# A change to a kernel

A Trainium2 kernel in raw Bass. Each change is traced through the code before it is run; then its result is given, and at the end why.

## The inputs

From the reference program:

~~~python
D_MODEL = 1024
BATCH = 1
SEQ = 256
DEPTH = 1
HEAD_DIM = 64
FOX_HEADS = 8
MOBA_HEADS = 8
FOX_WIDTH = FOX_HEADS * HEAD_DIM
MOBA_WIDTH = MOBA_HEADS * HEAD_DIM
MIX_WIDTH = FOX_WIDTH + MOBA_WIDTH
IN_WIDTH = 4 * FOX_WIDTH + FOX_HEADS + 4 * MOBA_WIDTH
FOX_Q_BLOCK = 128
MOBA_BLOCK = 256
MOBA_TOPK = 3
MOBA_Q_CHUNK = 16
RMS_EPS = 1e-6
kernel_name = "hybrid_fox_moba_block"
_drawn_inputs = setup_inputs
def setup_inputs(seed: int = 0) -> dict:
    key = jax.random.key(seed)
    kx, k1, k2, k3, k4, k5 = jax.random.split(key, 6)
    x = jax.random.normal(kx, (BATCH, SEQ, D_MODEL), jnp.float32)
    norm_pre_g = 1.0 + 0.02 * jax.random.normal(k1, (DEPTH, D_MODEL), jnp.float32)
    w_in = jax.random.normal(k2, (DEPTH, D_MODEL, IN_WIDTH), jnp.float32) * D_MODEL ** -0.5
    fox_forget_b = jax.random.uniform(k3, (DEPTH, FOX_HEADS), jnp.float32, minval=1.0, maxval=5.0)
    w_out = jax.random.normal(k4, (DEPTH, MIX_WIDTH, D_MODEL), jnp.float32) * MIX_WIDTH ** -0.5
    norm_post_g = 1.0 + 0.02 * jax.random.normal(k5, (DEPTH, D_MODEL), jnp.float32)
    return {"x": x, "norm_pre_g": norm_pre_g, "w_in": w_in, "fox_forget_b": fox_forget_b,
            "w_out": w_out, "norm_post_g": norm_post_g}
def setup_inputs(seed=0):
    import zlib
    import numpy as np
    out = dict(_drawn_inputs(seed))
    spreads = {}
    factors = {}
    for name, (base, spread) in spreads.items():
        noise = np.random.default_rng([zlib.crc32(name.encode()), seed]).standard_normal(out[name].shape)
        drawn = base * np.exp(spread * noise) if base else spread * noise
        out[name] = __import__('jax').numpy.asarray(drawn.astype(out[name].dtype))
    for name, factor in factors.items():
        out[name] = (out[name] * factor).astype(out[name].dtype)
    return out
~~~

## The kernel

This version passes the check below. Parts that the changes do not touch are left out, as marked.

~~~python
from contextlib import ExitStack
import concourse.bass as bass
from concourse import mybir
F32 = mybir.dt.float32
F32R = mybir.dt.float32r
ALU = mybir.AluOpType
ACT = mybir.ActivationFunctionType
AX_X = mybir.AxisListType.X
P = 128
SEQ = 256
D_MODEL = 1024
HEAD_DIM = 64
HEADS = 8
KT = D_MODEL // P
TT = SEQ // P
PAIRS = 2 * HEADS // 2
FOX_PAIRS = HEADS // 2
HALF = D_MODEL // 2
UNIT = 1024
V_UNITS, G_UNITS, QK_UNITS = 8, PAIRS, 2 * PAIRS
UNITS = V_UNITS + G_UNITS + QK_UNITS
QK_0 = V_UNITS + G_UNITS
RING = 4
OUT_OWN = 4
EPS = 1e-6
SCALE = HEAD_DIM ** -0.5
MASKED = -1e32
PARTS = ("hi", "lo")
X_LOADS = 4
WARM_UP = 9
N_CONST = 4
PASSES = ((0, 0), (0, 1), (1, 0))
NB = P + SEQ
def hybrid_layer(nc, xt, x, g_pre, w_units, w_f, f_bias, w_out, g_post, out):
    ctx = ExitStack()
    def sb(name, shape, dt=F32):
        return ctx.enter_context(nc.sbuf_tensor(name, shape, dt))
    def sem(name):
        return ctx.enter_context(nc.semaphore(name))
    with ctx:
        x_t = sb("x_t", [P, KT, SEQ])
        xg = [sb(f"xg_{n}", [P, KT, SEQ], F32R) for n in PARTS]
        h32 = sb("h32", [P, KT, SEQ])
        h = [sb(f"h_{n}", [P, KT, SEQ], F32R) for n in PARTS]
        squares = sb("squares", [P, KT, SEQ])
        gpre_col = sb("gpre_col", [P, KT])
        gpost_row = sb("gpost_row", [P, D_MODEL])
# ... lines 48 to 58 left out
        bias = sb("bias", [P, 2, NB])
        logits = sb("logits", [P, 2, NB])
        probs = sb("probs", [P, 2, NB])
        p_t0 = [sb(f"p_t0_{n}", [P, 2, SEQ], F32R) for n in PARTS]
        p_t1 = [sb(f"p_t1_{n}", [P, 2, P], F32R) for n in PARTS]
        gate = sb("gate", [P, PAIRS, SEQ])
        y32 = sb("y32", [P, SEQ])
        ident = sb("ident", [P, P])
        ones = sb("ones", [P, P])
        causal = sb("causal", [P, NB])
        dist = sb("dist", [P, NB])
        slope_col = sb("slope_col", [P, HEADS])
        diag = sb("diag", [P, TT, P])
        rrow = sb("rrow", [P, SEQ])
        ms = sb("ms", [P, TT])
        root = sb("root", [P, TT])
        rstd = sb("rstd", [P, TT])
        newton = sb("newton", [P, 2, TT])
        mx = sb("mx", [P, 4])
        neg_max = sb("neg_max", [P, 4])
        row_sum = sb("row_sum", [P, 4])
        row_inv = sb("row_inv", [P, 4])
        out_sq = sb("out_sq", [P, TT, 2])
        y = xg
        decay = squares
        x_nat = x_t[:, :, :].rearrange("p a b -> p (a b)").rearrange("p (t d) -> p t d", t=TT)
        fz = logits[0:HEADS, :, :].rearrange("p a n -> p (a n)").rearrange("p (a n) -> p a n", n=SEQ)
        ones_row = probs[0:HEADS, 0, 0:SEQ]
        f_neg = probs[0:HEADS, 1, 0:SEQ]
        scaled = [m[:, :, :].rearrange("p a n -> p (a n)")[:, 0:HALF] for m in (probs, logits)]
        junk = bias[:, :, :].rearrange("p a n -> p (a n)")[:, 0:HALF]
        decay_dram = nc.dram_tensor("decay_rows_scratch", (HEADS, SEQ), F32, kind="Internal").ap()
        bank = [ctx.enter_context(nc.psum_tensor(f"bank{b}", [P, HALF], F32)) for b in range(8)]
        v_banks = [[bank[2], bank[3]], [bank[4], bank[5]]]
        ssq_ps, rrow_ps, f_ps = bank[6], bank[1], bank[7]
        s0_ps = bank[2][:, 0:2 * P].rearrange("p (a n) -> p a n", a=2)
        s1_ps = bank[3][:, :].rearrange("p (a n) -> p a n", a=2)
        pt0_ps = bank[4][:, :].rearrange("p (a n) -> p a n", a=2)
        pt1_ps = bank[5][:, 0:2 * P].rearrange("p (a n) -> p a n", a=2)
        pv_ps = bank[6][:, :].rearrange("p (a n) -> p a n", a=2)
        out_groups = [(0, 0, bank[7]), (0, 1, bank[0]), (1, 0, bank[1]), (1, 1, bank[2])]
        def group_bank(t, c):
            return out_groups[2 * t + c][2]
        s_g_in, s_wf_in, s_fb_in = sem("g_pre_in"), sem("w_f_in"), sem("f_bias_in")
        s_x_in = [sem(f"x_in{c}") for c in range(X_LOADS)]
        s_gpost_in, s_xnat_in = sem("gpost_in"), sem("x_nat_in")
        s_raw_in = [sem(f"raw_in{s}") for s in range(RING)]
        s_raw_out_in = [sem(f"raw_out_in{s}") for s in range(2)]
        s_vpair_in = [sem(f"v_pair_in{s}") for s in range(2)]
        s_hi, s_lo = sem("unit_hi"), sem("unit_lo")
        s_used = sem("unit_used")
        s_ohi, s_olo = sem("out_unit_hi"), sem("out_unit_lo")
        s_pool, s_dve = sem("pool_chain"), sem("dve_chain")
        s_ones, s_const = sem("ones"), sem("constants")
        s_xghi, s_xglo = sem("xg_hi"), sem("xg_lo")
        s_table = sem("activation_table")
        s_wfg, s_f = sem("wfg_ready"), sem("f_ready")
        s_sq, s_sqsum, s_ssq = sem("squares_done"), sem("square_sums"), sem("ssq_ready")
        s_ms, s_root, s_rstd = sem("mean_square"), sem("root_ready"), sem("rstd_ready")
        s_diag, s_rbc, s_rrow = sem("diag_ready"), sem("rstd_broadcast"), sem("rrow_ready")
        s_fabs, s_fexp, s_fln = sem("f_abs"), sem("f_exp"), sem("f_ln")
# ... lines 120 to 122 left out
        s_gmul, s_gate = sem("gate_products"), sem("gates_ready")
        s_qhi, s_qlo = sem("q_hi"), sem("q_lo")
        s_khi, s_klo = sem("k_hi"), sem("k_lo")
        s_qk = sem("scores_ready")
        s_bias = sem("bias_ready")
        s_logits = sem("logits_ready")
        s_nmax = sem("neg_max_ready")
        s_exp = sem("exp_done")
        s_inv, s_norm = sem("row_inv_ready"), sem("probs_normed")
        s_pt = sem("probs_transposed")
        s_pthi, s_ptlo = sem("pt_hi"), sem("pt_lo")
        s_pv = sem("pv_ready")
        s_y, s_yhi, s_ylo = sem("y_ready"), sem("y_hi"), sem("y_lo")
        s_group = sem("out_group")
        s_osq, s_oms, s_oroot = sem("out_squares"), sem("out_mean_square"), sem("out_root")
        s_scaled = [sem(f"scaled{c}") for c in range(2)]
        s_fin = [sem(f"fin_ready{c}") for c in range(2)]
        s_stored = sem("stored")
        block = ctx.enter_context(nc.Block())
        @block.sync
        def _(sp):
            n = KT // X_LOADS
            sp.dma_start(gpre_col[:, :], g_pre).then_inc(s_g_in, 16)
            for c in range(X_LOADS):
                sp.dma_start(x_t[:, n * c:n * c + n, :], xt[:, n * c:n * c + n, :]).then_inc(s_x_in[c], 16)
                if c == 0:
                    sp.dma_start(wf[:, :, :], w_f).then_inc(s_wf_in, 16)
                sp.dma_start(raw[:, c, :], w_units[c]).then_inc(s_raw_in[c], 16)
            sp.dma_start(fb_col[:, :], f_bias).then_inc(s_fb_in, 16)
            def load_unit(r, s):
                sp.wait_ge(s_lo, r * RING + s + 1 - RING)
                sp.dma_start(raw[:, s, :], w_units[r * RING + s]).then_inc(s_raw_in[s], 16)
            for s in range(RING):
                load_unit(1, s)
            for u in range(V_UNITS, QK_0 + RING):
                load_unit(u // RING, u % RING)
                j = (u - V_UNITS - 3) // 2
                if u % 2 and 0 <= j < OUT_OWN:
                    if j > 1:
                        sp.wait_ge(s_olo, j - 1)
                    sp.dma_start(raw_out[:, j % 2, :], w_out[j]).then_inc(s_raw_out_in[j % 2], 16)
            sp.dma_start(gpost_row[:, :], g_post[0:1, :].to_broadcast((P, D_MODEL))).then_inc(s_gpost_in, 16)
            with sp.Fori(QK_0 // RING + 1, UNITS // RING) as r:
                for s in range(RING):
                    load_unit(r, s)
            for s in range(RING):
                sp.wait_ge(s_lo, UNITS + s + 1 - RING)
                sp.dma_start(raw[:, s, :], w_out[OUT_OWN + s]).then_inc(s_raw_in[s], 16)
            sp.wait_ge(s_h32, KT)
            sp.dma_start(x_nat, x).then_inc(s_xnat_in, 16)
            for t in range(TT):
                for c in range(2):
                    sp.wait_ge(s_fin[c], t + 1)
                    sp.dma_start(out[t, :, c * HALF:(c + 1) * HALF],
                                 x_nat[:, t, c * HALF:(c + 1) * HALF]).then_inc(s_stored, 16)
            sp.wait_ge(s_stored, 16 * len(out_groups))
        @block.gpsimd
        def _(pool):
            done = [0]
            def link(ins):
                done[0] += 1
                ins.then_inc(s_pool, 1)
                pool.wait_ge(s_pool, done[0])
            pool.memset(ones[:, :], 1.0).then_inc(s_ones, 1)
            link(pool.memset(ident[:, :], 0.0))
            pool.affine_select(out=ident[:, :], in_=ident[:, :], compare_op=ALU.not_equal, fill=1.0,
                               base=0, pattern=[[-1, P]], channel_multiplier=1).then_inc(s_const, 1)
            for n in range(2):
                pool.memset(k[n][:, :, :].bitcast(F32), 0.0).then_inc(s_const, 1)
            pool.memset(ones_row, 1.0).then_inc(s_const, 1)
            pool.memset(causal[:, :], 0.0).then_inc(s_pool, 1)
# ... lines 194 to 207 left out
            for c in range(1, X_LOADS):
                pool.wait_ge(s_sq, c + 1)
                link(pool.tensor_tensor(squares[:, 0:n, :], squares[:, 0:n, :], squares[:, n * c:n * c + n, :], ALU.add))
            pool.tensor_tensor(squares[:, 0, :], squares[:, 0, :], squares[:, 1, :], ALU.add).then_inc(s_sqsum, 1)
            def fox_bias(i):
                for lo, hi in ((0, P), (P, NB)):
                    last = pool.tensor_tensor(bias[:, :, lo:hi], decay[:, bass.ds(2 * i, 2), 0:hi - lo],
                                              causal[:, lo:hi].unsqueeze(1).to_broadcast((P, 2, hi - lo)), ALU.add)
                    if lo == 0:
                        last.then_inc(s_bias, 1)
                last.then_inc(s_bias, 1)
            def moba_bias(i):
                for lo, hi in ((0, P), (P, NB)):
                    pool.tensor_tensor(bias[:, :, lo:hi],
                                       dist[:, lo:hi].unsqueeze(1).to_broadcast((P, 2, hi - lo)),
                                       slope_col[:, bass.ds(2 * i - HEADS, 2)].unsqueeze(2).to_broadcast((P, 2, hi - lo)),
                                       ALU.mult).then_inc(s_bias, 1)
            def norm_probs(i):
                pool.wait_ge(s_inv, i + 1)
                for t, (lo, hi) in enumerate(((0, P), (P, NB))):
                    pool.tensor_tensor(probs[:, :, lo:hi], probs[:, :, lo:hi],
                                       row_inv[:, t::2].unsqueeze(2).to_broadcast((P, 2, hi - lo)),
                                       ALU.mult).then_inc(s_norm, 1)
            def y_low(i):
                pool.wait_ge(s_yhi, i + 1)
                pool.tensor_tensor(y[1][:, bass.ds(i, 1), :], y32[:, :].unsqueeze(1),
                                   y[0][:, bass.ds(i, 1), :].bitcast(F32), ALU.subtract).then_inc(s_ylo, 1)
            def out_unit_low(j):
                pool.wait_ge(s_ohi, j + 1)
                pool.tensor_tensor(wo[1][:, j, :], raw_out[:, j % 2, :], wo[0][:, j, :].bitcast(F32),
                                   ALU.subtract).then_inc(s_olo, 1)
# ... lines 239 to 245 left out
            fox_bias(1)
            norm_probs(0)
            with pool.Fori(2, FOX_PAIRS) as i:
                pool.wait_ge(s_logits, 4 * i)
                fox_bias(i)
                norm_probs(i - 1)
                y_low(i - 2)
            with pool.Fori(FOX_PAIRS, PAIRS) as i:
                pool.wait_ge(s_logits, 4 * i)
                moba_bias(i)
                norm_probs(i - 1)
                y_low(i - 2)
            norm_probs(PAIRS - 1)
            y_low(PAIRS - 2)
            y_low(PAIRS - 1)
            for t in range(TT):
                pool.wait_ge(s_xnat_in, 16)
                pool.wait_ge(s_scaled[1], t + 1)
                pool.tensor_tensor(x_nat[:, t, HALF:], x_nat[:, t, HALF:], scaled[1], ALU.add).then_inc(s_fin[1], 1)
        @block.scalar
        def _(act):
            def unit_high(s, n, used=None):
                act.wait_ge(s_raw_in[s], n)
                if used is not None:
                    act.wait_ge(s_used, used)
                nc.scalar.activation(w[0][:, s, :], raw[:, s, :], ACT.Copy).then_inc(s_hi, 1)
            def out_unit_high(j):
                act.wait_ge(s_raw_out_in[j % 2], 16 * (j // 2 + 1))
                nc.scalar.activation(wo[0][:, j, :], raw_out[:, j % 2, :], ACT.Copy).then_inc(s_ohi, 1)
            act.wait_ge(s_ones, 1)
            nc.scalar.activation(root[:, 0:1], ones[:, 0:1], ACT.Copy).then_inc(s_table, 1)
            act.wait_ge(s_g_in, 16)
            n = KT // X_LOADS
            def square(c):
                nc.scalar.activation(squares[:, n * c:n * c + n, :], x_t[:, n * c:n * c + n, :],
                                     ACT.Square).then_inc(s_sq, 1)
            for c in range(X_LOADS):
                act.wait_ge(s_x_in[c], 16)
# ... lines 284 to 293 left out
            act.wait_ge(s_ms, 1)
            act.wait_ge(s_table, 1)
            nc.scalar.activation(root[:, :], ms[:, :], ACT.Sqrt).then_inc(s_root, 1)
            def value_high(c):
                act.wait_ge(s_used, 4 * c + 4)
                act.wait_ge(s_rstd, 1)
                for t in range(TT):
                    nc.scalar.activation(v[:, t, c * HALF:(c + 1) * HALF], v_banks[c][t][:, :], ACT.Copy,
                                         scale=rstd[:, t:t + 1]).then_inc(s_vhi, 1)
            unit_high(3, 32, 4)
            value_high(0)
# ... lines 305 to 307 left out
            act.wait_ge(s_fexp, 1)
            nc.scalar.activation(fz[:, 2, :], fz[:, 1, :], ACT.Ln, bias=1.0).then_inc(s_fln, 1)
            unit_high(1, 48, 6)
            value_high(1)
            def gate_round(r):
                for s in range(RING):
                    unit_high((s + 2) % RING, 16 * (r + 1 + (s + 2) // RING), r * RING + s - 1)
                    if r == V_UNITS // RING and s == 0:
                        act.wait_ge(s_decay, 1)
                        act.dma_start(decay_dram, fz[:, 0, :]).then_inc(s_decay_st, 16)
                    if r > V_UNITS // RING and s % 2 == 0:
                        part = slice(s // 2 * KT // 2, (s // 2 + 1) * KT // 2)
                        act.wait_ge(s_h32, (s // 2 + 1) * KT // 2)
                        nc.scalar.activation(h[0][:, part, :], h32[:, part, :], ACT.Copy).then_inc(s_hhi, 1)
                    if s % 2 and r * RING + s < QK_0 - 1:
                        out_unit_high(r * 2 - V_UNITS // 2 + s // 2)
# ... lines 324 to 327 left out
            def fetch_values(i, b):
                act.dma_start(v_pair[:, b, :, :].bitcast(F32), v[:, :, bass.ds(i * P, P)].bitcast(F32)).then_inc(s_vpair_in[b], 16)
            def probs_high(i):
                act.wait_ge(s_pt, i + 1)
                nc.scalar.activation(p_t0[0][:, :, :], pt0_ps, ACT.Copy).then_inc(s_pthi, 1)
                nc.scalar.activation(p_t1[0][:, :, :], pt1_ps, ACT.Copy).then_inc(s_pthi, 1)
            def exps(i):
                for a in range(2):
                    act.wait_ge(s_nmax, 2 * i + a + 1)
                    for t, (lo, hi) in enumerate(((0, P), (P, NB))):
                        c = 2 * a + t
                        nc.scalar.activation(probs[:, a, lo:hi], logits[:, a, lo:hi], ACT.Exp,
                                             bias=neg_max[:, c:c + 1], scale=SCALE,
                                             accum_out=row_sum[:, c:c + 1]).then_inc(s_exp, 1)
            def y_high(i):
                act.wait_ge(s_y, 2 * i + 2)
                nc.scalar.activation(y[0][:, bass.ds(i, 1), :], y32[:, :].unsqueeze(1), ACT.Copy).then_inc(s_yhi, 1)
            def query_high(i, b):
                act.wait_ge(s_used, QK_0 + 1 + 2 * i)
                nc.scalar.activation(q[0][:, b, :], bank[0][:, 0:SEQ], ACT.Copy).then_inc(s_qhi, 1)
            def key_high(i):
                act.wait_ge(s_used, QK_0 + 2 + 2 * i)
                for a in range(2):
                    rows = slice(a * HEAD_DIM, (a + 1) * HEAD_DIM)
                    nc.scalar.activation(k[0][rows, a, :], bank[1][rows, 0:SEQ], ACT.Copy).then_inc(s_khi, 1)
            def gates_silu():
                act.wait_ge(s_gmul, PAIRS)
                nc.scalar.activation(gate[:, :, :], gate[:, :, :], ACT.Silu).then_inc(s_gate, 1)
            def attend(i, b, n, first=0, fresh=False):
                unit_high((2 * b + 2) % RING, n, 2 * i + QK_0 - 1)
                if first == 0 and not fresh:
                    act.wait_ge(s_pv, i - 2)
                    y_high(i - 3)
                if first != 1:
                    fetch_values(i - 1, 1 - b)
                query_high(i, b)
                unit_high((2 * b + 3) % RING, n, 2 * i + QK_0)
                if first == 0:
                    probs_high(i - 2)
                if first != 1:
                    exps(i - 1)
                key_high(i)
# ... lines 370 to 373 left out
            act.wait_ge(s_vlo, 4)
            attend(1, 1, 16 * (QK_0 // RING + 2), first=2)
            attend(2, 0, 16 * (QK_0 // RING + 2), fresh=True)
            attend(3, 1, 16 * (QK_0 // RING + 3))
            with act.Fori(2, PAIRS // 2) as it:
                for b in range(2):
                    attend(2 * it + b, b, 16 * (it + QK_0 // RING + 1 + b))
            unit_high(2, 16 * (UNITS // RING + 1), UNITS - 1)
            act.wait_ge(s_pv, PAIRS - 2)
            y_high(PAIRS - 3)
            fetch_values(PAIRS - 1, 1)
            unit_high(3, 16 * (UNITS // RING + 1), UNITS)
            probs_high(PAIRS - 2)
            exps(PAIRS - 1)
            y_high(PAIRS - 2)
            act.wait_ge(s_pv, PAIRS - 1)
            probs_high(PAIRS - 1)
            y_high(PAIRS - 1)
            nc.scalar.activation(junk[:, 0:1], rstd[:, 0:1], ACT.Sqrt).then_inc(s_osq, 1)
            act.wait_ge(s_osq, 1)
            for t in range(TT):
                for c in range(2):
                    act.wait_ge(s_group, 2 * t + c + 1)
                    nc.scalar.activation(junk, group_bank(t, c)[:, :], ACT.Square,
                                         accum_out=out_sq[:, t, c:c + 1]).then_inc(s_osq, 1)
                    act.wait_ge(s_osq, 2 * t + c + 2)
                act.wait_ge(s_oms, t + 1)
                nc.scalar.activation(root[:, t:t + 1], ms[:, t:t + 1], ACT.Sqrt).then_inc(s_oroot, 1)
        @block.vector
        def _(dve):
            done = [0]
            def link(ins):
                done[0] += 1
                ins.then_inc(s_dve, 1)
                dve.wait_ge(s_dve, done[0])
            def unit_low(s, count):
                dve.wait_ge(s_hi, count)
                nc.vector.tensor_tensor(w[1][:, s, :], raw[:, s, :], w[0][:, s, :].bitcast(F32),
                                        ALU.subtract).then_inc(s_lo, 1)
            dve.wait_ge(s_g_in, 16)
            dve.wait_ge(s_wf_in, 16)
            nc.vector.tensor_tensor(wfg[:, :, :], wf[:, :, :],
                                    gpre_col[:, :].unsqueeze(2).to_broadcast((P, KT, HEADS)), ALU.mult).then_inc(s_wfg, 1)
            for j in range(KT):
                if j and j % (KT // X_LOADS) == 0:
# ... lines 419 to 425 left out
            dve.wait_ge(s_ssq, 1)
            nc.vector.tensor_scalar(ms[:, :], ssq_ps[:, 0:TT], 1.0 / D_MODEL, EPS, ALU.mult, ALU.add).then_inc(s_ms, 1)
            dve.wait_ge(s_root, 1)
            inv, step = newton[:, 0, :], newton[:, 1, :]
# ... lines 430 to 432 left out
            link(nc.vector.tensor_scalar(step, step, -0.5, 1.5, ALU.mult, ALU.add))
            nc.vector.tensor_tensor(rstd[:, :], inv, step, ALU.mult).then_inc(s_rstd, 1)
            dve.wait_ge(s_rstd, 1)
            dve.wait_ge(s_const, N_CONST)
            for t in range(TT):
                nc.vector.tensor_scalar(diag[:, t, :], ident[:, :], rstd[:, t:t + 1], None, ALU.mult).then_inc(s_diag, 1)
            unit_low(3, 8)
            def value_low(c):
                for t in range(TT):
                    dve.wait_ge(s_vhi, 2 * c + t + 1)
                    cols = slice(c * HALF, (c + 1) * HALF)
                    nc.vector.scalar_tensor_tensor(out=v[:, TT + t, cols], in0=v_banks[c][t][:, :],
                                                   scalar=rstd[:, t:t + 1], in1=v[:, t, cols].bitcast(F32),
                                                   op0=ALU.mult, op1=ALU.subtract).then_inc(s_vlo, 1)
            dve.wait_ge(s_rbc, 1)
            nc.vector.tensor_copy(rrow[:, :], rrow_ps[:, 0:SEQ]).then_inc(s_rrow, 1)
# ... lines 449 to 460 left out
            link(nc.vector.scalar_tensor_tensor(out=fz[:, 1, :], in0=fz[:, 2, :], scalar=1.0 / SCALE, in1=f_neg,
                                                op0=ALU.mult, op1=ALU.subtract))
            nc.vector.tensor_tensor_scan(fz[:, 0, :], ones_row, fz[:, 1, :], 0.0, ALU.mult, ALU.add).then_inc(s_decay, 1)
            value_low(1)
            def gate_round(r):
                for s in range(RING):
                    unit_low((s + 2) % RING, r * RING + s + 3)
                    if r == V_UNITS // RING:
                        for j in (2 * s, 2 * s + 1):
                            nc.vector.scalar_tensor_tensor(out=h32[:, j, :], in0=x_t[:, j, :],
                                                           scalar=gpre_col[:, j:j + 1], in1=rrow[:, :],
                                                           op0=ALU.mult, op1=ALU.mult).then_inc(s_h32, 1)
                    u = r * RING + s
                    dve.wait_ge(s_used, u + 1)
                    nc.vector.tensor_tensor(gate[:, u - V_UNITS, :], bank[s % 2][:, 0:SEQ], rrow[:, :],
                                            ALU.mult).then_inc(s_gmul, 1)
                    if r > V_UNITS // RING and s % 2 == 0:
                        dve.wait_ge(s_hhi, s // 2 + 1)
# ... lines 479 to 483 left out
            def probs_low(i):
                for n, (dst, src) in enumerate(((p_t0, pt0_ps), (p_t1, pt1_ps))):
                    dve.wait_ge(s_pthi, 2 * i + n + 1)
                    nc.vector.tensor_tensor(dst[1][:, :, :], src, dst[0][:, :, :].bitcast(F32),
                                            ALU.subtract).then_inc(s_ptlo, 1)
            def scores_there(i):
                dve.wait_ge(s_qk, i + 1)
                dve.wait_ge(s_bias, 2 * i + 2)
            def row_logits(i, a):
                for t, (lo, hi, ps) in enumerate(((0, P, s0_ps), (P, NB, s1_ps))):
                    c = 2 * a + t
                    nc.vector.tensor_tensor_reduce(out=logits[:, a, lo:hi], in0=ps[:, a, :], in1=bias[:, a, lo:hi],
                                                   scale=1.0, scalar=-3.0e38, op0=ALU.add, op1=ALU.max,
                                                   accum_out=mx[:, c:c + 1]).then_inc(s_logits, 1)
                dve.wait_ge(s_logits, 4 * i + 2 * a + 2)
                nc.vector.tensor_scalar(neg_max[:, 2 * a:2 * a + 2], mx[:, 2 * a:2 * a + 2], -SCALE, None,
                                        ALU.mult).then_inc(s_nmax, 1)
            def row_inverses(i):
                dve.wait_ge(s_exp, 4 * i + 4)
                nc.vector.reciprocal(row_inv[:, :], row_sum[:, :]).then_inc(s_inv, 1)
            def query_low(i, b):
                dve.wait_ge(s_qhi, i + 1)
                nc.vector.tensor_tensor(q[1][:, b, :], bank[0][:, 0:SEQ], q[0][:, b, :].bitcast(F32),
                                        ALU.subtract).then_inc(s_qlo, 1)
            def key_low(i):
                dve.wait_ge(s_khi, 2 * i + 2)
                for a in range(2):
                    rows = slice(a * HEAD_DIM, (a + 1) * HEAD_DIM)
                    nc.vector.tensor_tensor(k[1][rows, a, :], bank[1][rows, 0:SEQ], k[0][rows, a, :].bitcast(F32),
                                            ALU.subtract).then_inc(s_klo, 1)
            def gated(i):
                dve.wait_ge(s_pv, i + 1)
                for a in range(2):
                    rows = slice(a * HEAD_DIM, (a + 1) * HEAD_DIM)
                    nc.vector.tensor_tensor(y32[rows, :].unsqueeze(1), pv_ps[rows, a:a + 1, :],
                                            gate[rows, bass.ds(i, 1), :], ALU.mult).then_inc(s_y, 1)
            def attend(i, b, first=0):
                unit_low((2 * b + 2) % RING, QK_0 + 3 + 2 * i)
                if first == 0 and not (isinstance(i, int) and i == 2):
                    dve.wait_ge(s_norm, 2 * i - 2)
                if first != 1:
                    scores_there(i - 1)
                query_low(i, b)
                if first != 1:
                    row_logits(i - 1, 0)
                    row_logits(i - 1, 1)
                if first == 0:
                    probs_low(i - 2)
                unit_low((2 * b + 3) % RING, QK_0 + 4 + 2 * i)
                if first != 1:
                    row_inverses(i - 1)
                key_low(i)
                if first == 0:
                    if not (isinstance(i, int) and i == 2):
                        dve.wait_ge(s_ylo, i - 2)
                    gated(i - 2)
# ... lines 540 to 546 left out
                    attend(2 * it + b, b)
            unit_low(2, UNITS + 3)
            scores_there(PAIRS - 1)
            row_logits(PAIRS - 1, 0)
            row_logits(PAIRS - 1, 1)
            probs_low(PAIRS - 2)
            unit_low(3, UNITS + 4)
            row_inverses(PAIRS - 1)
            dve.wait_ge(s_ylo, PAIRS - 2)
            gated(PAIRS - 2)
            probs_low(PAIRS - 1)
            dve.wait_ge(s_ylo, PAIRS - 1)
            gated(PAIRS - 1)
            dve.wait_ge(s_gpost_in, 16)
            dve.wait_ge(s_xnat_in, 16)
            for t in range(TT):
                r, a, m = newton[:, 0, t:t + 1], newton[:, 1, t:t + 1], ms[:, t:t + 1]
                dve.wait_ge(s_osq, 2 * t + 2)
                link(nc.vector.tensor_scalar(a, out_sq[:, t, 0:1], 1.0 / D_MODEL, EPS, ALU.mult, ALU.add))
                dve.wait_ge(s_osq, 2 * t + 3)
                nc.vector.scalar_tensor_tensor(out=m, in0=out_sq[:, t, 1:2], scalar=1.0 / D_MODEL, in1=a,
                                               op0=ALU.mult, op1=ALU.add).then_inc(s_oms, 1)
                dve.wait_ge(s_oms, t + 1)
                dve.wait_ge(s_oroot, t + 1)
                link(nc.vector.reciprocal(r, root[:, t:t + 1]))
                link(nc.vector.scalar_tensor_tensor(out=a, in0=r, scalar=m, in1=r, op0=ALU.mult, op1=ALU.mult))
                link(nc.vector.tensor_scalar(a, a, -0.5, 1.5, ALU.mult, ALU.add))
                nc.vector.tensor_tensor(rstd[:, t:t + 1], r, a, ALU.mult).then_inc(s_rstd, 1)
                dve.wait_ge(s_rstd, t + 2)
                for c in (1, 0):
                    cols = slice(c * HALF, (c + 1) * HALF)
                    if t:
                        dve.wait_ge(s_fin[c], 1)
                    nc.vector.scalar_tensor_tensor(out=scaled[c], in0=group_bank(t, c)[:, :],
                                                   scalar=rstd[:, t:t + 1], in1=gpost_row[:, cols],
                                                   op0=ALU.mult, op1=ALU.mult).then_inc(s_scaled[c], 1)
                dve.wait_ge(s_scaled[0], t + 1)
                nc.vector.tensor_tensor(x_nat[:, t, 0:HALF], x_nat[:, t, 0:HALF], scaled[0], ALU.add).then_inc(s_fin[0], 1)
        @block.tensor
        def _(pe):
            def products(dst, stationary, moving, count, step=None):
                n = 0
                for j in range(count):
                    for a, b in PASSES:
                        n += 1
                        last = nc.tensor.matmul(dst, stationary(a, j), moving(b, j), start=n == 1,
                                                stop=n == count * len(PASSES))
                return last
            def value_unit(u):
                c, m = divmod(u, V_UNITS // 2)
                pe.wait_ge(s_lo, u + 1)
                if u < V_UNITS // 2:
                    pe.wait_ge(s_xglo, 2 * m + 2)
                for n in range(2):
                    j = 2 * m + n
                    for a, b in PASSES:
                        for t in range(TT):
                            last = nc.tensor.matmul(v_banks[c][t][:, :], xg[a][:, j, t * P:(t + 1) * P],
                                                    w[b][:, u % RING, n * HALF:(n + 1) * HALF],
                                                    start=j == 0 and (a, b) == PASSES[0],
                                                    stop=j == KT - 1 and (a, b) == PASSES[-1])
                last.then_inc(s_used, 1)
            def forget(c):
                pe.wait_ge(s_x_in[c], 16)
                for j in range(c * KT // X_LOADS, (c + 1) * KT // X_LOADS):
                    last = nc.tensor.matmul(f_ps[0:HEADS, 0:SEQ], wfg[:, j, :], x_t[:, j, :], start=j == 0, stop=j == KT - 1)
                return last
# ... lines 614 to 627 left out
            for t in range(TT):
                last = nc.tensor.matmul(ssq_ps[:, t:t + 1], squares[:, 0, t * P:(t + 1) * P], ones[:, 0:1],
                                        start=True, stop=True)
            last.then_inc(s_ssq, 1)
            for u in range(4, 6):
                value_unit(u)
            pe.wait_ge(s_diag, TT)
            for t in range(TT):
                last = nc.tensor.matmul(rrow_ps[:, t * P:(t + 1) * P], ones[:, :], diag[:, t, :], start=True, stop=True)
            last.then_inc(s_rbc, 1)
            for u in range(6, V_UNITS):
                value_unit(u)
            def column_unit(dst, s, x_parts):
                last = products(dst[:, 0:SEQ], lambda a, j: w[a][:, s, j * P:(j + 1) * P],
                                lambda b, j: x_parts[b][:, j, :], KT)
                last.then_inc(s_used, 1)
            def gate_unit(s, u):
                pe.wait_ge(s_lo, u + 1)
                column_unit(bank[s % 2], s, xg)
# ... lines 647 to 655 left out
            def scores(i, b):
                pe.wait_ge(s_qlo, i + 1)
                pe.wait_ge(s_klo, 2 * i + 2)
                for n, (x, z) in enumerate(PASSES):
                    nc.tensor.matmul(s0_ps, q[x][:, b, 0:P], k[z][:, :, 0:P], start=n == 0, stop=n == 2)
                for n, (x, z) in enumerate(PASSES):
                    last = nc.tensor.matmul(s1_ps, q[x][:, b, P:SEQ], k[z][:, :, :], start=n == 0, stop=n == 2)
                last.then_inc(s_qk, 1)
            def transposes(i):
                pe.wait_ge(s_norm, 2 * i + 2)
                for a in range(2):
                    nc.tensor.transpose(pt0_ps[:, a, 0:P], probs[:, a, 0:P], ident[:, :])
                    nc.tensor.transpose(pt0_ps[:, a, P:SEQ], probs[:, a, P:2 * P], ident[:, :])
                    last = nc.tensor.transpose(pt1_ps[:, a, :], probs[:, a, 2 * P:3 * P], ident[:, :])
                last.then_inc(s_pt, 1)
            def values(i, b, loads):
                pe.wait_ge(s_vpair_in[b], 16 * loads)
                pe.wait_ge(s_ptlo, 2 * i + 2)
                order = [(0, PASSES[0])] + [(1, x) for x in PASSES] + [(0, x) for x in PASSES[1:]]
                for n, (t, (x, z)) in enumerate(order):
                    dst = pv_ps if t == 0 else pv_ps[:, :, P:SEQ]
                    last = nc.tensor.matmul(dst, v_pair[:, b, x * TT + t, :], (p_t0, p_t1)[t][z][:, :, :],
                                            start=n == 0, stop=n == len(order) - 1)
                last.then_inc(s_pv, 1)
            def query(i, b):
                pe.wait_ge(s_lo, QK_0 + 1 + 2 * i)
                column_unit(bank[0], 2 * b, h)
            def key(i, b):
                pe.wait_ge(s_lo, QK_0 + 2 + 2 * i)
                column_unit(bank[1], 2 * b + 1, h)
# ... lines 686 to 693 left out
            key(1, 1)
            def attend(i, b, loads, first=False):
                pe.wait_ge(s_qlo, i)
                query(i, b)
                pe.wait_ge(s_logits, 4 * i - 4)
                scores(i - 1, 1 - b)
                if not first:
                    pe.wait_ge(s_ptlo, 2 * i - 4)
                transposes(i - 2)
                key(i, b)
                if not first:
                    pe.wait_ge(s_y, 2 * i - 4)
                values(i - 2, b, loads)
            attend(2, 0, 1, first=True)
            attend(3, 1, 1)
            with pe.Fori(2, PAIRS // 2) as it:
                for b in range(2):
                    attend(2 * it + b, b, it)
            def out_part(g, pairs):
                t, c, dst = out_groups[g]
                cols = slice(c * HALF, (c + 1) * HALF)
                for p in pairs:
                    for a, b in PASSES:
                        wide = wo[b][:, p, cols] if p < OUT_OWN else w[b][:, p - OUT_OWN, cols]
                        last = nc.tensor.matmul(dst[:, :], y[a][:, p, t * P:(t + 1) * P], wide,
                                                start=p == 0 and (a, b) == PASSES[0],
                                                stop=p == PAIRS - 1 and (a, b) == PASSES[-1])
                return last
            pe.wait_ge(s_olo, OUT_OWN)
            pe.wait_ge(s_ylo, OUT_OWN)
            out_part(0, range(0, 4))
            pe.wait_ge(s_logits, 4 * PAIRS - 4)
            scores(PAIRS - 1, 1)
            pe.wait_ge(s_ptlo, 2 * PAIRS - 4)
            transposes(PAIRS - 2)
            pe.wait_ge(s_lo, UNITS + 2)
            pe.wait_ge(s_ylo, PAIRS - 2)
            out_part(0, range(4, 6))
            pe.wait_ge(s_y, 2 * PAIRS - 4)
            values(PAIRS - 2, 0, PAIRS // 2)
            out_part(1, range(0, 6))
            pe.wait_ge(s_ptlo, 2 * PAIRS - 2)
            transposes(PAIRS - 1)
            out_part(2, range(0, 4))
            pe.wait_ge(s_y, 2 * PAIRS - 2)
            values(PAIRS - 1, 1, PAIRS // 2)
            out_part(2, range(4, 6))
            pe.wait_ge(s_logits, 4 * PAIRS)
            out_part(3, range(0, 4))
            pe.wait_ge(s_lo, UNITS + 4)
            pe.wait_ge(s_ylo, PAIRS)
            out_part(0, range(6, PAIRS)).then_inc(s_group, 1)
            out_part(1, range(6, PAIRS)).then_inc(s_group, 1)
            out_part(2, range(6, PAIRS)).then_inc(s_group, 1)
            out_part(3, range(4, PAIRS)).then_inc(s_group, 1)
def kernel(**inputs):
    import numpy as np
    import concourse.bacc as bacc
    from concourse.bass_utils import run_bass_kernel_spmd
    x = np.asarray(inputs["x"])[0]
    w_in = np.asarray(inputs["w_in"])[0]
    group = HEADS * HEAD_DIM
    names = ["qa", "ka", "va", "ga", "fa", "qb", "kb", "vb", "gb"]
    widths = [group] * 4 + [HEADS] + [group] * 4
    starts = np.cumsum([0] + widths)
    cols = {n: w_in[:, s:s + width] for n, s, width in zip(names, starts, widths)}
    def tiles(m):
        return m.reshape(KT, P, m.shape[1]).transpose(1, 0, 2)
    units = [tiles(m)[:, 2 * n:2 * n + 2].reshape(P, UNIT) for m in (cols["va"], cols["vb"]) for n in range(KT // 2)]
    def pair_unit(kind, p):
        m = cols[kind + ("a" if p < FOX_PAIRS else "b")]
        c = (p % FOX_PAIRS) * P
        return tiles(m[:, c:c + P]).reshape(P, UNIT)
    units += [pair_unit("g", p) for p in range(PAIRS)]
    for p in range(PAIRS):
        units += [pair_unit("q", p), pair_unit("k", p)]
    arrays = {
        "xt": tiles(x.T),
        "x": x.reshape(TT, P, D_MODEL).transpose(1, 0, 2),
        "g_pre": np.asarray(inputs["norm_pre_g"])[0].reshape(KT, P).T,
        "w_units": np.stack(units),
        "w_f": tiles(cols["fa"]),
        "f_bias": np.asarray(inputs["fox_forget_b"])[0].reshape(HEADS, 1),
        "w_out": np.asarray(inputs["w_out"])[0].reshape(PAIRS, P, D_MODEL),
        "g_post": np.asarray(inputs["norm_post_g"])[0].reshape(1, D_MODEL),
    }
    arrays = {n: np.ascontiguousarray(a) for n, a in arrays.items()}
    nc = bacc.Bacc("TRN2", target_bir_lowering=False, num_devices=1)
    aps = {n: nc.dram_tensor("in_" + n, a.shape, mybir.dt.from_np(a.dtype), kind="ExternalInput").ap()
           for n, a in arrays.items()}
    aps["out"] = nc.dram_tensor("out_0", (TT, P, D_MODEL), F32, kind="ExternalOutput").ap()
    hybrid_layer(nc, **aps)
    result = run_bass_kernel_spmd(nc, [{"in_" + n: a for n, a in arrays.items()}], core_ids=[0])
    return result.results[0]["out_0"].reshape(1, SEQ, D_MODEL)
~~~

## The check

Each version is built for the chip and then run in the instruction-level simulator with its race detector on. The run must end, and the outputs must be finite and agree with the reference within bounds. A version can fail by a data race, a semaphore race, a deadlock, NaN or inf, wrong values, a read of memory that it has not written, or a refusal by the build. The simulator fills memory that was never written with NaN and refuses most reads of bytes that still belong to an earlier tile.

## Change 1, to the kernel above

~~~diff
--- before.py
+++ after.py
@@ -78,15 +78,15 @@
         neg_max = sb("neg_max", [P, 4])
         row_sum = sb("row_sum", [P, 4])
         row_inv = sb("row_inv", [P, 4])
-        out_sq = sb("out_sq", [P, TT, 2])
+        out_sq = sb("out_sq", [P, 5])
         y = xg
         decay = squares
         x_nat = x_t[:, :, :].rearrange("p a b -> p (a b)").rearrange("p (t d) -> p t d", t=TT)
         fz = logits[0:HEADS, :, :].rearrange("p a n -> p (a n)").rearrange("p (a n) -> p a n", n=SEQ)
         ones_row = probs[0:HEADS, 0, 0:SEQ]
         f_neg = probs[0:HEADS, 1, 0:SEQ]
-        scaled = [m[:, :, :].rearrange("p a n -> p (a n)")[:, 0:HALF] for m in (probs, logits)]
-        junk = bias[:, :, :].rearrange("p a n -> p (a n)")[:, 0:HALF]
+        junk = squares[:, :, :].rearrange("p a b -> p (a b)").rearrange("p (t d) -> p t d", t=TT)
+        y_post = h32[:, :, :].rearrange("p a b -> p (a b)").rearrange("p (t d) -> p t d", t=TT)
         decay_dram = nc.dram_tensor("decay_rows_scratch", (HEADS, SEQ), F32, kind="Internal").ap()
         bank = [ctx.enter_context(nc.psum_tensor(f"bank{b}", [P, HALF], F32)) for b in range(8)]
         v_banks = [[bank[2], bank[3]], [bank[4], bank[5]]]
@@ -96,9 +96,9 @@
         pt0_ps = bank[4][:, :].rearrange("p (a n) -> p a n", a=2)
         pt1_ps = bank[5][:, 0:2 * P].rearrange("p (a n) -> p a n", a=2)
         pv_ps = bank[6][:, :].rearrange("p (a n) -> p a n", a=2)
-        out_groups = [(0, 0, bank[7]), (0, 1, bank[0]), (1, 0, bank[1]), (1, 1, bank[2])]
-        def group_bank(t, c):
-            return out_groups[2 * t + c][2]
+        out_groups = [(0, slice(0, HALF), bank[7][:, :]), (0, slice(HALF, D_MODEL), bank[0][:, :]),
+                      (1, slice(0, HALF), bank[1][:, :]), (1, slice(HALF, HALF + SEQ), bank[2][:, 0:SEQ]),
+                      (1, slice(HALF + SEQ, D_MODEL), bank[3][:, 0:SEQ])]
         s_g_in, s_wf_in, s_fb_in = sem("g_pre_in"), sem("w_f_in"), sem("f_bias_in")
         s_x_in = [sem(f"x_in{c}") for c in range(X_LOADS)]
         s_gpost_in, s_xnat_in = sem("gpost_in"), sem("x_nat_in")
@@ -135,8 +135,8 @@
         s_y, s_yhi, s_ylo = sem("y_ready"), sem("y_hi"), sem("y_lo")
         s_group = sem("out_group")
         s_osq, s_oms, s_oroot = sem("out_squares"), sem("out_mean_square"), sem("out_root")
-        s_scaled = [sem(f"scaled{c}") for c in range(2)]
-        s_fin = [sem(f"fin_ready{c}") for c in range(2)]
+        s_ypost, s_yscaled = sem("y_post_ready"), sem("y_post_scaled")
+        s_fin = [[sem(f"fin_ready{t}{c}") for c in range(2)] for t in range(TT)]
         s_stored = sem("stored")
         block = ctx.enter_context(nc.Block())
         @block.sync
@@ -170,12 +170,11 @@
                 sp.dma_start(raw[:, s, :], w_out[OUT_OWN + s]).then_inc(s_raw_in[s], 16)
             sp.wait_ge(s_h32, KT)
             sp.dma_start(x_nat, x).then_inc(s_xnat_in, 16)
-            for t in range(TT):
-                for c in range(2):
-                    sp.wait_ge(s_fin[c], t + 1)
-                    sp.dma_start(out[t, :, c * HALF:(c + 1) * HALF],
-                                 x_nat[:, t, c * HALF:(c + 1) * HALF]).then_inc(s_stored, 16)
-            sp.wait_ge(s_stored, 16 * len(out_groups))
+            for t, c in ((0, 0), (0, 1), (1, 0)):
+                sp.wait_ge(s_fin[t][c], 1)
+                sp.dma_start(out[t, :, c * HALF:(c + 1) * HALF],
+                             x_nat[:, t, c * HALF:(c + 1) * HALF]).then_inc(s_stored, 16)
+            sp.wait_ge(s_stored, 16 * 2 * TT)
         @block.gpsimd
         def _(pool):
             done = [0]
@@ -258,10 +257,13 @@
             norm_probs(PAIRS - 1)
             y_low(PAIRS - 2)
             y_low(PAIRS - 1)
-            for t in range(TT):
-                pool.wait_ge(s_xnat_in, 16)
-                pool.wait_ge(s_scaled[1], t + 1)
-                pool.tensor_tensor(x_nat[:, t, HALF:], x_nat[:, t, HALF:], scaled[1], ALU.add).then_inc(s_fin[1], 1)
+            pool.wait_ge(s_xnat_in, 16)
+            pool.wait_ge(s_ypost, 2)
+            pool.wait_ge(s_rstd, 2)
+            pool.tensor_tensor(y_post[:, 0, HALF:], y_post[:, 0, HALF:], rstd[:, 0:1].to_broadcast((P, HALF)),
+                               ALU.mult).then_inc(s_yscaled, 1)
+            pool.wait_ge(s_yscaled, 1)
+            pool.tensor_tensor(x_nat[:, 0, HALF:], x_nat[:, 0, HALF:], y_post[:, 0, HALF:], ALU.add).then_inc(s_fin[0][1], 1)
         @block.scalar
         def _(act):
             def unit_high(s, n, used=None):
@@ -389,16 +391,16 @@
             act.wait_ge(s_pv, PAIRS - 1)
             probs_high(PAIRS - 1)
             y_high(PAIRS - 1)
-            nc.scalar.activation(junk[:, 0:1], rstd[:, 0:1], ACT.Sqrt).then_inc(s_osq, 1)
-            act.wait_ge(s_osq, 1)
-            for t in range(TT):
-                for c in range(2):
-                    act.wait_ge(s_group, 2 * t + c + 1)
-                    nc.scalar.activation(junk, group_bank(t, c)[:, :], ACT.Square,
-                                         accum_out=out_sq[:, t, c:c + 1]).then_inc(s_osq, 1)
-                    act.wait_ge(s_osq, 2 * t + c + 2)
-                act.wait_ge(s_oms, t + 1)
-                nc.scalar.activation(root[:, t:t + 1], ms[:, t:t + 1], ACT.Sqrt).then_inc(s_oroot, 1)
+            nc.scalar.activation(junk[:, 0, 0:1], rstd[:, 0:1], ACT.Sqrt).then_inc(s_table, 1)
+            act.wait_ge(s_table, 2)
+            for n, (t, cols, group) in enumerate(out_groups):
+                act.wait_ge(s_group, n + 1)
+                nc.scalar.activation(junk[:, t, cols], group, ACT.Square, accum_out=out_sq[:, n:n + 1]).then_inc(s_osq, 1)
+                if cols.stop == D_MODEL:
+                    act.wait_ge(s_oms, t + 1)
+                    nc.scalar.activation(root[:, t:t + 1], ms[:, t:t + 1], ACT.Sqrt).then_inc(s_oroot, 1)
+            act.wait_ge(s_fin[TT - 1][1], 1)
+            act.dma_start(out[TT - 1, :, HALF:], x_nat[:, TT - 1, HALF:]).then_inc(s_stored, 16)
         @block.vector
         def _(dve):
             done = [0]
@@ -559,13 +561,23 @@
             gated(PAIRS - 1)
             dve.wait_ge(s_gpost_in, 16)
             dve.wait_ge(s_xnat_in, 16)
-            for t in range(TT):
+            def times_g(n):
+                t, cols, group = out_groups[n]
+                dve.wait_ge(s_osq, n + 1)
+                nc.vector.tensor_tensor(y_post[:, t, cols], group, gpost_row[:, cols], ALU.mult).then_inc(s_ypost, 1)
+            def out_rstd(t, groups):
                 r, a, m = newton[:, 0, t:t + 1], newton[:, 1, t:t + 1], ms[:, t:t + 1]
-                dve.wait_ge(s_osq, 2 * t + 2)
-                link(nc.vector.tensor_scalar(a, out_sq[:, t, 0:1], 1.0 / D_MODEL, EPS, ALU.mult, ALU.add))
-                dve.wait_ge(s_osq, 2 * t + 3)
-                nc.vector.scalar_tensor_tensor(out=m, in0=out_sq[:, t, 1:2], scalar=1.0 / D_MODEL, in1=a,
-                                               op0=ALU.mult, op1=ALU.add).then_inc(s_oms, 1)
+                for n in groups:
+                    dve.wait_ge(s_osq, n + 1)
+                    if n == groups[0]:
+                        ins = nc.vector.tensor_scalar(m, out_sq[:, n:n + 1], 1.0 / D_MODEL, EPS, ALU.mult, ALU.add)
+                    else:
+                        ins = nc.vector.scalar_tensor_tensor(out=m, in0=out_sq[:, n:n + 1], scalar=1.0 / D_MODEL,
+                                                             in1=m, op0=ALU.mult, op1=ALU.add)
+                    if n != groups[-1]:
+                        link(ins)
+                ins.then_inc(s_oms, 1)
+                times_g(groups[-1])
                 dve.wait_ge(s_oms, t + 1)
                 dve.wait_ge(s_oroot, t + 1)
                 link(nc.vector.reciprocal(r, root[:, t:t + 1]))
@@ -573,15 +585,19 @@
                 link(nc.vector.tensor_scalar(a, a, -0.5, 1.5, ALU.mult, ALU.add))
                 nc.vector.tensor_tensor(rstd[:, t:t + 1], r, a, ALU.mult).then_inc(s_rstd, 1)
                 dve.wait_ge(s_rstd, t + 2)
-                for c in (1, 0):
-                    cols = slice(c * HALF, (c + 1) * HALF)
-                    if t:
-                        dve.wait_ge(s_fin[c], 1)
-                    nc.vector.scalar_tensor_tensor(out=scaled[c], in0=group_bank(t, c)[:, :],
-                                                   scalar=rstd[:, t:t + 1], in1=gpost_row[:, cols],
-                                                   op0=ALU.mult, op1=ALU.mult).then_inc(s_scaled[c], 1)
-                dve.wait_ge(s_scaled[0], t + 1)
-                nc.vector.tensor_tensor(x_nat[:, t, 0:HALF], x_nat[:, t, 0:HALF], scaled[0], ALU.add).then_inc(s_fin[0], 1)
+            def residual(t, c, groups):
+                dve.wait_ge(s_ypost, groups)
+                cols = slice(c * HALF, (c + 1) * HALF)
+                nc.vector.scalar_tensor_tensor(out=x_nat[:, t, cols], in0=y_post[:, t, cols], scalar=rstd[:, t:t + 1],
+                                               in1=x_nat[:, t, cols], op0=ALU.mult, op1=ALU.add).then_inc(s_fin[t][c], 1)
+            times_g(0)
+            out_rstd(0, (0, 1))
+            times_g(2)
+            residual(0, 0, 1)
+            times_g(3)
+            out_rstd(1, (2, 3, 4))
+            residual(1, 0, 3)
+            residual(1, 1, 5)
         @block.tensor
         def _(pe):
             def products(dst, stationary, moving, count, step=None):
@@ -710,12 +726,11 @@
                 for b in range(2):
                     attend(2 * it + b, b, it)
             def out_part(g, pairs):
-                t, c, dst = out_groups[g]
-                cols = slice(c * HALF, (c + 1) * HALF)
+                t, cols, dst = out_groups[g]
                 for p in pairs:
                     for a, b in PASSES:
                         wide = wo[b][:, p, cols] if p < OUT_OWN else w[b][:, p - OUT_OWN, cols]
-                        last = nc.tensor.matmul(dst[:, :], y[a][:, p, t * P:(t + 1) * P], wide,
+                        last = nc.tensor.matmul(dst, y[a][:, p, t * P:(t + 1) * P], wide,
                                                 start=p == 0 and (a, b) == PASSES[0],
                                                 stop=p == PAIRS - 1 and (a, b) == PASSES[-1])
                 return last
@@ -737,15 +752,13 @@
             out_part(2, range(0, 4))
             pe.wait_ge(s_y, 2 * PAIRS - 2)
             values(PAIRS - 1, 1, PAIRS // 2)
-            out_part(2, range(4, 6))
             pe.wait_ge(s_logits, 4 * PAIRS)
             out_part(3, range(0, 4))
+            out_part(4, range(0, 4))
             pe.wait_ge(s_lo, UNITS + 4)
             pe.wait_ge(s_ylo, PAIRS)
-            out_part(0, range(6, PAIRS)).then_inc(s_group, 1)
-            out_part(1, range(6, PAIRS)).then_inc(s_group, 1)
-            out_part(2, range(6, PAIRS)).then_inc(s_group, 1)
-            out_part(3, range(4, PAIRS)).then_inc(s_group, 1)
+            for g, first in enumerate((6, 6, 4, 4, 4)):
+                out_part(g, range(first, PAIRS)).then_inc(s_group, 1)
 def kernel(**inputs):
     import numpy as np
     import concourse.bacc as bacc
~~~

### Trace

1. Hunks in order.
 - `out_sq` goes from [P, 2, 2] to [P, 5]. `junk` moves from `bias` to `squares`, and `y_post` is a new view of `h32`. `scaled` goes.
 - `out_groups` has five entries: bank7, bank0, bank1, bank2[0:256] and bank3[0:256].
 - `s_scaled` goes. `s_ypost`, `s_yscaled` and a 2x2 `s_fin` arrive.
 - SP stores three quarters, then waits `s_stored` for 64.
 - Pool finishes quarter (0,1) only.
 - ACT: the table warm-up increments `s_table`, the five squares run without a wait between them, and the last store is issued here.
 - DVE: `times_g`, `out_rstd`, `residual`.
 - PE: `out_part` takes slices, and the tail is regrouped.

2. Shapes. `squares` and `h32` are [P, 8, 256], 2048 floats per partition, so the view (t d) with t=2 has d=1024. `junk[:, 1, 512:768]` is [P,256] and matches `bank[2][:, 0:SEQ]`. `out_sq` has columns 0..4 for n=0..4. SBUF grows by one float per partition and there are two more semaphores, so no space sum is needed.

3. Does every group get all eight pairs, once each?
 - g0: 0-3, 4-5, then 6-7. g1: 0-5, then 6-7.
 - g2: 0-3, then 4-7, as the removed `out_part(2, range(4, 6))` is covered by first=4.
 - g3 and g4: 0-3, then 4-7.
 - `start` is true only at p=0 of the first pass, `stop` at p=7 of the last.
 
 The widths 512+512 and 512+256+256 both cover 1024 columns.

4. Can a start flag damage another group? The Trainium skill's PSUM page says a first matmul clears the bits of its whole bank over the quadrants written. The five groups sit in five banks, 7, 0, 1, 2 and 3, so none clears another's bits.

5. Bank 3 is the new destination. Its former content is `s1_ps`, read by `row_logits`. Each pair gives four `s_logits` increments, so pair 7 ends at 32. PE does `pe.wait_ge(s_logits, 4 * PAIRS)` = 32 before `out_part(3, range(0, 4))` and `out_part(4, range(0, 4))`. Both readers of banks 2 and 3 are finished. `scores(7)`, the last other writer there, ran before those reads. Closed by that wait.

6. Operands of the PE tail. `wo` pairs 0..3 are behind `pe.wait_ge(s_olo, OUT_OWN)`. Pairs 4..7 use `w` slots 0..3, all behind `pe.wait_ge(s_lo, UNITS + 4)`. `y` is behind `pe.wait_ge(s_ylo, PAIRS)`, which precedes the final loop. `s_group` then climbs 1..5 in group order, as matmuls complete in order.

7. ACT and DVE both read each output bank: can they meet? ACT reads group n after `act.wait_ge(s_group, n + 1)`. `times_g(n)` waits `s_osq` >= n+1, which only the completed square n supplies. With n=0, DVE is in bank 7 while ACT may be in bank 0. With n=3, DVE is in bank 2 while ACT may be in bank 3. n=4 needs `s_osq` 5. PE's unfinished groups are in later banks. No collision pair remains.

8. The old squares waited on each other because they shared `junk`. Now the targets are (0,0:512), (0,512:1024), (1,0:512), (1,512:768) and (1,768:1024), which are disjoint. The warm-up writes `junk[:, 0, 0:1]`, overlapping group 0. The printed `s_table` count is 1 from the start and 2 from this warm-up, so `act.wait_ge(s_table, 2)` orders the pair and the warm-up's read of `rstd`. The partly omitted ACT lines are not guessed at.

9. Who still reads `squares` when ACT writes it? `decay` is that buffer, read by `fox_bias` for pairs 0..3, each ending in a `s_bias` increment. DVE's `scores_there(3)` needs `s_bias` 8 and precedes `gated(7)`, whose `s_y` 16 ACT waits for in `y_high(7)`. ACT's write follows the last decay read. The old square and sum readers are earlier still.

10. Who still reads `h32` when DVE writes `y_post`? ACT's two copies into `h[0]` increment `s_hhi`, and DVE waits for 1 and 2 in gate round 3. The low halves of `h` come from DVE itself and their exact lines are omitted. The printed PE queries consume `h`, and later DVE waits on PE counts lie between, so the distance is large.

11. DVE order, by hand.
 - `times_g(0)`: `s_ypost` 1.
 - `out_rstd(0, (0,1))`: osq 1, ms[:,0] linked; osq 2, in-place add, `s_oms` 1; `times_g(1)` gives `s_ypost` 2; waits `s_oroot` 1; Newton with links; `s_rstd` 2, waited.
 - `times_g(2)`: 3. `residual(0,0,1)`. `times_g(3)`: 4.
 - `out_rstd(1, (2,3,4))`: two links, then `s_oms` 2; `times_g(4)` gives 5; `s_oroot` 2; `s_rstd` 3.
 - `residual(1,0,3)` and `residual(1,1,5)`.
 
 The Vector page warns that consecutive DVE operations do not make a read-after-write safe. Here each such read has its `link`, or a wait on `s_oms`, `s_rstd` or `s_ypost`.

12. Do these counts name the right writers? `s_ypost` is raised only by DVE, in the order of groups 0 to 4. The reads need group 0 (count 1), group 2 (count 3) and groups 3, 4 (count 5). Pool needs group 1 and waits for 2. All match.

13. Can the cycle ACT-DVE lock? ACT at n=1 waits `s_oms` 1, which needs `s_osq` 2, already issued by ACT. At n=4 it waits `s_oms` 2, needing `s_osq` 5, also issued. DVE's `residual(0,0)` waits for nothing from Pool. Pool's tail starts after `y_low(7)`, so PE's `s_ylo` 8 does not depend on it. No cycle.

14. Pool: `y_post[:, 0, HALF:]` is scaled in place by `rstd[:, 0:1]` after `s_rstd` 2. DVE later writes only `rstd[:, 1:2]` and never returns to that `y_post` half. `s_yscaled` 1 precedes the add. All operands are SBUF, as GpSimd requires. DVE's `times_g` has one PSUM input and writes fp32 to SBUF, which is legal.

15. Stores. Each quarter waits on its own `s_fin`, including ACT's after `s_fin[1][1]`. `s_stored` gets 3x16 from SP and 16 from ACT. SP waits for 64, reachable only when all four have landed, so mixed completion order does not matter. The four `out` regions are disjoint, and `x_nat` was loaded before any add (`s_xnat_in`).

16. Arithmetic: sum of squares/1024 + EPS, with EPS applied once at `groups[0]`. The result is x + (y*g)*rstd, the same product in another order.

17. Weighing. No step produced a fault. The riskiest new access is PE writing bank 3 over the old scores, closed by `pe.wait_ge(s_logits, 4 * PAIRS)`. The residual doubt lies in omitted uses of `s_table` and in the shared `s_stored`. The forecast is a pass.

Verdict before the run: it passes the check (chance of passing: 88 in 100).

### Result

The version passed the check.

## Why change 1 passed

A near version failed with a data race:

~~~text
PsumBankConflict: PSUM bank conflict (core 0): Activation READ(bank7) and the earlier DVE READ(bank7) both use PSUM bank 7, partitions 0-31, and nothing orders them: the earlier instruction is DVE instruction #228 and engine Activation is only synchronized with DVE instructions through #227.
Prior Instruction I-1070 : DVE TensorTensor wait:S[out_group]>=1 out=[dt.float32@h32_set:[[2048, 128], [1, 512]]] in=[dt.float32@bank7_set:[[512, 128], [1, 512]], dt.float32@gpost_row_set:[[1024, 128], [1, 512]]] op=AluOpType.mult  update:S[y_post_ready]++1
[cut]
~~~

From that version to this one:

~~~diff
--- before.py
+++ after.py
@@ -564,5 +564,5 @@
             def times_g(n):
                 t, cols, group = out_groups[n]
-                dve.wait_ge(s_group, n + 1)
+                dve.wait_ge(s_osq, n + 1)
                 nc.vector.tensor_tensor(y_post[:, t, cols], group, gpost_row[:, cols], ALU.mult).then_inc(s_ypost, 1)
             def out_rstd(t, groups):
@@ -578,4 +578,5 @@
                         link(ins)
                 ins.then_inc(s_oms, 1)
+                times_g(groups[-1])
                 dve.wait_ge(s_oms, t + 1)
                 dve.wait_ge(s_oroot, t + 1)
@@ -591,10 +592,8 @@
                                                in1=x_nat[:, t, cols], op0=ALU.mult, op1=ALU.add).then_inc(s_fin[t][c], 1)
             times_g(0)
-            times_g(1)
             out_rstd(0, (0, 1))
             times_g(2)
             residual(0, 0, 1)
             times_g(3)
-            times_g(4)
             out_rstd(1, (2, 3, 4))
             residual(1, 0, 3)
~~~

The easiest place to break is the pair of readers of each output bank: ACT's `ACT.Square` and DVE's `times_g(n)`. Here `times_g(n)` does `dve.wait_ge(s_osq, n + 1)`. Only the squares in this tail raise `s_osq`, once each and in group order, so the square of group n has finished before DVE reads its bank.

The near version had `dve.wait_ge(s_group, n + 1)`. That wait orders DVE after PE's matmuls only, and ACT waits on the same `s_group` count, so both engines were released together. The message names I-1070, a DVE multiply with `wait:S[out_group]>=1`, reading `bank7`, which is `times_g(0)`. The Activation read of bank 7 carries no printed id but is likely the square of group 0. Nothing orders the two.

The rule comes from the message and from the Trainium skill's PSUM page: two different engines may not be in one bank and quadrant at once, reads against reads included. On a chip the page gives an error status and mostly wrong data for colliding readers; the near version was not run there. The first hunk adds the missing order. With it, `times_g(0)` works on bank 7 while ACT may already be in bank 0. The moved `times_g` calls are not needed for that order.

The trace in hindsight. The forecast was right. Step 7 decided it: it paired both readers and closed them with `s_osq` >= n+1. Step 6 is false in one detail: not all products of pairs 4..7 are behind `pe.wait_ge(s_lo, UNITS + 4)`. `out_part(0, range(4, 6))` and `out_part(1, range(0, 6))` read `w` slots 0 and 1 behind `pe.wait_ge(s_lo, UNITS + 2)`, and their `y` pairs 4 and 5 are behind `pe.wait_ge(s_ylo, PAIRS - 2)`. Those counts cover these operands, so the forecast does not change. Step 1 is loosely worded: the squares no longer wait on each other, but waits on `s_group` and `s_oms` still stand between them.

Step 17 ranked bank 3 as the riskiest access, whereas the near run broke on the readers of step 7; the bank 3 ordering by `s_logits` 32 also holds.

Step 10 rests partly on omitted lines for the low halves of `h`, and "the distance is large" is not an ordering. The `s_hhi` waits close the ACT readers there. Step 17 left `s_table` uses in omitted lines open. The pass settles both doubts for the simulator only.

To carry over. When a PSUM result gains a second reading engine, check that one reader waits for the other's completion count. A wait by both on the producer's semaphore leaves the two reads unordered, and reads of one bank and quadrant by two engines collide.
